# A change to a kernel

A Trainium2 kernel in raw Bass. Each change is traced through the code before it is run; then its result is given, and at the end why.

## The inputs

From the reference program:

~~~python
D_MODEL = 1024
BATCH = 1
SEQ = 512
DEPTH = 2
N_EVEN = (DEPTH + 1) // 2
N_ODD = DEPTH // 2
HGRN_HEADS = 4
HGRN_DK = 128
HGRN_DV = 128
HGRN_QK_WIDTH = HGRN_HEADS * HGRN_DK
HGRN_V_WIDTH = HGRN_HEADS * HGRN_DV
HGRN_CHUNK = 32
S5_WIDTH = D_MODEL // 2
S5_GROUP = 16
S5_GROUPS = S5_WIDTH // S5_GROUP
S5_STATE = 64
EVEN_PROJ = 2 * HGRN_QK_WIDTH + 2 * HGRN_V_WIDTH + S5_WIDTH
EVEN_MIX = HGRN_V_WIDTH + S5_WIDTH
GDN_HEADS = 8
GDN_DK = 128
GDN_DV = 128
GDN_QK = GDN_HEADS * GDN_DK
GDN_V = GDN_HEADS * GDN_DV
GDN_CONV = 4
GDN_CHUNK = 64
ODD_PROJ = 2 * GDN_QK + 2 * GDN_V + 2 * GDN_HEADS
PEER_HEADS = 8
PEER_NKEYS = 128
PEER_EXPERTS = PEER_NKEYS * PEER_NKEYS
PEER_DKEY = 256
PEER_DHALF = PEER_DKEY // 2
PEER_TOPK = 16
PEER_BLOCK = 128
RMS_EPS = 1e-6
L2_EPS = 1e-6
kernel_name = 'hybrid_hgrn2_s5_gdn_peer'
~~~

The reference program's inputs, by name, type and shape:

~~~text
x: float32 [1, 512, 1024]
norm_mix_w: float32 [2, 1024]
norm_ffn_w: float32 [2, 1024]
norm_out_w: float32 [1024]
ev_in_w: float32 [1, 1024, 2560]
ev_out_w: float32 [1, 1024, 1024]
hgrn_lb: float32 [2, 512]
hgrn_gn_w: float32 [1, 128]
s5_a_re: float32 [1, 32, 64]
s5_a_im: float32 [1, 32, 64]
s5_log_dt: float32 [1, 32]
s5_b_re: float32 [1, 32, 64, 16]
s5_b_im: float32 [1, 32, 64, 16]
s5_c_re: float32 [1, 32, 16, 64]
s5_c_im: float32 [1, 32, 16, 64]
s5_d: float32 [1, 32, 16]
s5_glu_w: float32 [1, 512, 512]
od_in_w: float32 [1, 1024, 4112]
od_out_w: float32 [1, 1024, 1024]
gdn_conv_w: float32 [1, 4, 3072]
gdn_a_log: float32 [1, 8]
gdn_dt_bias: float32 [1, 8]
gdn_gn_w: float32 [1, 128]
peer_wq: float32 [2, 1024, 2048]
peer_sub_keys: float32 [2, 2, 128, 128]
peer_u: float32 [2, 16384, 1024]
peer_v: float32 [2, 16384, 1024]
~~~

## The kernel

This version passes the check below. Parts that the changes do not touch are left out, as marked.

~~~python
import math
from contextlib import ExitStack
import concourse.bass as bass
from concourse import mybir
F32 = mybir.dt.float32
I32 = mybir.dt.int32
U32 = mybir.dt.uint32
ALU = mybir.AluOpType
ACT = mybir.ActivationFunctionType
AX = mybir.AxisListType
P = 128
D = 1024
# ... lines 13 to 22 left out
TOPK = 16
# ... lines 24 to 31 left out
NS = 8
NS_LONG = 15
PAIRS = 4
HEADS = PH * TT
GT = 2 * P
ROUNDS = 2 * HEADS
ROUTE_SLOT = 11
NSLOT = 4
SMALL = [("norm_w", 5 * DC), ("s5_are", ST), ("s5_aim", ST), ("s5_ldt", ST), ("s5_d", 4),
         ("lb", 8), ("gn", 2), ("conv", 96), ("ab", 16), ("ba_w", DC * 16), ("keys", 4 * NK)]
SMALL_AT = {}
_at = 0
for _n, _w in SMALL:
    SMALL_AT[_n] = (_at, _w)
    _at += _w
NSMALL = _at
ARENA = 42888
class Chain:
    def __init__(self, eng, sem):
        self.eng, self.sem, self.base, self.k = eng, sem, 0, 0
    def link(self, ins):
        self.k += 1
        ins.then_inc(self.sem, 1)
        self.eng.wait_ge(self.sem, self.base + self.k)
def query_at(gi, q):
    r = (-2, 11, 30, 46)[gi] + q
    return 16 * r + (8 if r == 0 else 5 if r % 8 == 0 and r > 0 else 2)
def head_in_at(g, hd):
    return 13 + 25 * hd if g else (-167, -152, -119, -107)[hd]
def head_at(g, hd):
    return head_in_at(1, hd) + 5 if g else (-139, -132, -112, -100)[hd]
def state_at(g, st):
    return 6 + 7 * st if g else 4 * st - 134
def proj_at(g, x):
    if x[0] != "u":
        return head_in_at(g, x[0]) + 3 * x[1]
    return 1 + 3 * x[1] if g else (-170, -155, -128, -123)[x[1]]
PROJ = [("u", i) for i in range(4)] + [(hd, j) for hd in range(HG) for j in range(4)]
PROJ_N = {(g, x): 20 * g + n for g in range(2) for n, x in enumerate(sorted(PROJ, key=lambda x: proj_at(g, x)))}
def mixed_at(g):
    return state_at(g, ST) + 2
def first_at(m):
    return 16 * (17, 33)[m]
def spread(part):
    raw, at, by = SPREAD[part]
    return lambda t: at + (t - raw) * by
SPREAD = {"even": (1, 8, 1.05), 0: (16 * 17, 16 * 16, 1.08), 1: (16 * 33, 16 * 32, 1.11)}
def back_at(m, p):
    return first_at(m) + 32 + 6 * m + 34 * p
def front_at(m, p):
    return back_at(m, p - 1) + 7 if p else first_at(m) + 11 + 6 * m
def z_at(m, c):
    if m == 0:
        return back_at(0, 3) + (14 + 1.5 * c if c < 3 else 35 + 1.5 * (c - 3))
    return first_at(1) + 11 + (1.5 * c if c < 4 else 9 + 2.5 * (c - 4))
def z_banks(m):
    return (0, 1, 2, 3) if m else (0, 1, 0, 1)
def gated(n):
    return n if n <= 4 else n + 4
def front_step(p):
    return 3 if p else 2.5
def out_at(gi):
    return (0, 126, z_at(0, DC) + 2, back_at(1, 3) + 34)[gi]
LONG_FROM = 46 * TOPK
def slot_of(at):
    return at % NS if at < LONG_FROM else (at - LONG_FROM) % NS_LONG
SLOT_BEFORE, SLOT_USE = {}, {}
_uses = {}
for _i in range(ROUNDS * TOPK):
    _held = _uses.setdefault(slot_of(_i), [])
# ... lines 102 to 107 stand in the diff
    return (0, 2.5, 2, 2)[gi]
def out_slot(gi):
    return spread(("even", 0, 1)[gi - 1])
def g_slot(g):
    return spread("even") if g else None
def weight_order():
    todo = []
    for g in range(2):
        for x in PROJ:
            at = x[1] if x[0] == "u" else (8, 4, 12, 16)[x[1]] + x[0]
            todo.append((spread("even")(proj_at(g, x)) if g else proj_at(g, x), 1, "e_mm", PROJ_N[g, x], at))
    for gi in range(4):
        for q in range(PH):
            for c in range(2):
                todo.append((query_at(gi, q) + 1.5 * c, 0, "q_mm", (PH * gi + q) * 2 + c,
                             (28, 84)[gi // 2] + 2 * q + c))
        if gi:
            for c in range(8):
                todo.append((out_slot(gi)(out_at(gi) + out_step(gi) * c), 1, "o_mm", 8 * (gi - 1) + c, (20, 76)[gi // 2] + c))
    for m in range(2):
        for p in range(4):
            for i in range(6):
                todo.append((spread(m)(front_at(m, p) + front_step(p) * i), 1, "m_mm", (4 * m + p) * 6 + i,
                             44 + 8 * (i // 2) + 2 * p + i % 2))
    todo.sort()
    return todo
WROUND = [int(x[0] // TOPK) for x in weight_order()]
WEIGHTS = [x[2:] for x in weight_order()]
WSLOT = {(x[0], x[1]): n for n, x in enumerate(WEIGHTS)}
def side_order():
    todo = [(-10, "q", 0, -1), (-9, "sc", 0, -1), (-8, "q", 0, -2), (-7, "sc", 0, -2), (-6, "x", 0, 0), (-5.5, "x", 0, 1),
            (-5, "x", 0, 2), (-4.5, "x", 0, 3), (4.5, "q", 0, 0), (6.7, "sc", 0, 0)]
    for gi in range(4):
        for q in range(PH):
            if gi or q > 1:
                todo += [(query_at(gi, q) + 1.5, "q", gi, q), (query_at(gi, q) + 4.5, "sc", gi, q)]
    for t in range(1, 2 * TT):
        todo += [(rows_at(t, i), "x", t, i) for i in range(4)]
    for t in range(2 * TT):
        todo += [(TOPK * (PH * t + 8) + (2, 3, 4.5)[i], "hy", t, i) for i in range(3)]
    todo.sort()
    return [x[1:] for x in todo]
SIDE = {x: n for n, x in enumerate(side_order())}
SIDE_MM = {}
_n = 0
for _x in SIDE:
    _n += _x[0] != "q"
    SIDE_MM[_x] = _n
def states_before(n):
    return 2 * min(n, 4) + max(n - 4, 0)
class Paced:
    def __init__(self, start, steps, slot=None):
        self.start, self.steps, self.slot = start, steps, slot or (lambda t: t)
        self.due = self.slot(start)
    def upto(self, now):
        while self.due <= now:
            step = next(self.steps, None)
            self.due = math.inf if step is None else self.slot(self.start + step)
def trunk(nc, xT, wall, glu_w, s5_b, s5_bt, s5_c, small, uv_tab, out):
    ctx = ExitStack()
    with ctx:
        def sb(name, shape, dt=F32):
            return ctx.enter_context(nc.sbuf_tensor(name, shape, dt))
        def sem(name):
            return ctx.enter_context(nc.semaphore(name))
# ... lines 173 to 276 left out
        ring = region(9728, NS, 2 * D)
        ring_more = region(28160, NS_LONG - NS, 2 * D)
        def pair_row(at, part):
            n = slot_of(at)
            row = ring[:, n, :] if n < NS else ring_more[:, n - NS, :]
            return row[:, D * part:D * part + D]
        def whole_row(at):
            n = slot_of(at)
            return ring[:, n, :] if n < NS else ring_more[:, n - NS, :]
# ... lines 286 to 297 left out
        wdiag = scr[:, 0, :].rearrange("p (b j c) -> p b j c", b=PAIRS, j=2)
# ... lines 299 to 305 left out
        swap, place = sel[:, 0:P], sel[:, P:P + 64]
# ... lines 307 to 315 left out
        def tl(j):
            return slice(P * j, P * j + P)
        def own_tokens(gi):
            return slice(GT * (gi % 2), GT * (gi % 2) + GT)
        def rcol(i, n, dt=F32):
            return cols[:, i:i + n].bitcast(dt) if dt is not F32 else cols[:, i:i + n]
# ... lines 322 to 330 left out
        gate = [rcol(352 + 16 * i, TOPK) for i in range(2)]
        gate_hi = rcol(448, 8)
        dots = [rcol(384 + 16 * i, TOPK) for i in range(2)]
        gelu = [rcol(416 + 16 * i, TOPK) for i in range(2)]
# ... lines 335 to 338 left out
        s = {n: sem(n) for n in (
# ... lines 340 to 347 left out
            "ids_found", "ids_mm", "gate_found", "gate_mm",
            "soft_in", "soft_exp", "ids_ready", "dot_done", "v_free", "gelu_ready", "w_ready",
# ... lines 350 to 364 left out
        def _(sp):
# ... lines 366 to 368 left out
                if n >= NSLOT:
                    before = WEIGHTS[n - NSLOT]
                    sp.wait_ge(s[before[0]], before[1] + 1)
                sp.dma_start(wring[:, n % NSLOT, :, :], wall[WEIGHTS[n][2]]).then_inc(w_arrived[n % NSLOT], 16)
            for n in range(NSLOT):
                load(n)
            sp.dma_start(bw, s5_b).then_inc(s["bc_loaded"], 16)
            sp.dma_start(bT, s5_bt).then_inc(s["bc_loaded"], 16)
            sp.dma_start(cw[:, 0:2], s5_c).then_inc(s["bc_loaded"], 16)
            sp.dma_start(h[:, :, own_tokens(1)], xT[:, :, own_tokens(1)]).then_inc(x_loaded[1], 16)
            sp.dma_start(glu_w2[0], glu_w).then_inc(s["glu_loaded"], 16)
            for c in range(4):
                sp.dma_start(first_w[c], wall[20 + c]).then_inc(s["first_w"], 16)
            for n in range(NSLOT, len(WEIGHTS)):
                if n == 14:
                    sp.wait_ge(s["k0_ready"], 1)
                    for c in range(4, DC):
                        sp.dma_start(first_w[c], wall[20 + c]).then_inc(s["first_w"], 16)
                if WROUND[n] < 0:
                    load(n)
            def store(t):
                sp.wait_ge(s["tile_normed"], t - 1)
                sp.dma_start(out[:, :, P * (t - TT):P * (t - TT) + P], ysq).then_inc(s["out_stored"], 16)
            def load_z(chunks):
                for c in chunks:
                    sp.dma_start(z_w[c], wall[68 + c]).then_inc(s["z_loaded"], 16)
            for r in range(ROUNDS + 1):
                if r == 26:
                    sp.wait_ge(s["qk_mm"], 4)
                    sp.wait_ge(s["qd_ready"], 4)
                    load_z(range(3))
                if r == 27:
                    sp.wait_ge(s["go_done"], 4)
                    sp.wait_ge(s["z_mm"], 3)
                    load_z(range(3, 6))
                    sp.wait_ge(s["mix1_ready"], 4)
                    sp.wait_ge(s["z_loaded"], 96)
                    load_z(range(6, DC))
                if r == 7:
                    sp.wait_ge(s["e_mm"], 40)
                    sp.dma_start(glu_w2[1], glu_w).then_inc(s["glu_loaded"], 16)
                for n in range(NSLOT, len(WEIGHTS)):
                    if WROUND[n] == r:
                        load(n)
                t = (r - 9) // PH
                if r >= 41 and (r - 9) % PH == 0:
                    store(t)
            store(2 * TT - 1)
            sp.wait_ge(s["out_stored"], 16 * TT)
        @block.gpsimd
        def _(pool):
            own = Chain(pool, s["pool_own"])
            pool.memset(ident[:, :], 0.0)
            pool.memset(mean_d[:, :], 1.0 / D)
            pool.memset(mean_h[:, :], 1.0 / P)
            pool.memset(maskc[:, :], 1.0)
            own.link(pool.memset(ones[:, :], 1.0))
            pool.affine_select(out=ident[:, :], in_=ident[:, :], compare_op=ALU.not_equal, fill=1.0, base=0,
                               pattern=[[-1, P]], channel_multiplier=1)
            pool.affine_select(out=maskc[:, :], in_=maskc[:, :], compare_op=ALU.is_ge, fill=0.0, base=0,
                               pattern=[[1, P]], channel_multiplier=-1)
            pool.iota(iota16[:, :], [[1, TOPK]], base=0, channel_multiplier=0,
                      allow_small_or_imprecise_dtypes=True)
            row = scr[:, 0, 0:P].bitcast(I32)
            col = scr[:, 0, P:2 * P].bitcast(I32)
# ... lines 434 to 447 stand in the diff
                    out=whole_row(at), out_offset=None, in_=uv_tab,
                    in_offset=bass.IndirectOffsetOnAxis(ap=ids[g % 2][:, k:k + 1], axis=0)
                ).then_inc(arrived[slot_of(at)], 16)
            for r in range(ROUNDS):
                if r == 14:
                    row = zT[:, 0, 0:P].bitcast(I32)
                    col = zT[:, 0, P:2 * P].bitcast(I32)
                    pool.wait_ge(s["xn_ready"], 2)
                    pool.iota(row, [[0, P]], base=0, channel_multiplier=1)
# ... lines 457 to 462 stand in the diff
                for k in range(DC):
                    if k % 4 == 0:
                        pe.wait_ge(s["sq_ready"], 2 * g + k // 4 + 1)
                    mm = pe.matmul(ps[(2, 6)[g]][:, 0:GT], mean_d[:, :], (halves, halves1)[g][:, k, :], start=(k == 0),
                                   stop=(k == DC - 1))
                mm.then_inc(s["sum_ready"], 1)
            pe.wait_ge(s["const_pool"], 1)
            norm_sum(0)
            def second_norm():
                pe.wait_ge(s["u_ready"], 4)
                norm_sum(1)
                yield 0
            def weights(stream, count, half, o, rhs, first=True):
                n = WSLOT[stream, count]
                if half == 0:
                    pe.wait_ge(w_arrived[n % NSLOT], 16 * (n // NSLOT + 1))
                for k in range(4 * half, 4 * half + 4):
                    mm = pe.matmul(o, wring[:, n % NSLOT, k, :], rhs[k], start=(first and k == 0),
                                   stop=(k == DC - 1), skip_group_check=True)
                if half:
                    mm.then_inc(s[stream], 1)
            side = ps[7]
            def side_free(key):
                if SIDE[key]:
                    pe.wait_ge(s["side_done"], SIDE[key])
            def query(gi, q, c):
                if c == 0:
                    side_free(("q", gi, q))
                    pe.wait_ge(s["xn_ready"], gi + 1)
                for half in range(2):
                    weights("q_mm", (PH * gi + q) * 2 + c, half, side[:, GT * c:GT * c + GT],
                            [xn[:, k, :] for k in range(DC)])
            def scores(gi, q):
                side_free(("sc", gi, q))
                for j in range(4):
                    mm = pe.matmul(side[:, tl(j)], pq[:, j % 2, tl(j // 2)], keys[:, gi // 2, j % 2, :],
                                   start=(j == 0), stop=(j == 3), skip_group_check=True)
                mm.then_inc(s["side_mm"], 1)
            def to_rows(t, i):
                side_free(("x", t, i))
                if t == 0:
                    pe.wait_ge(s["xn_first"], 1)
                else:
                    pe.wait_ge(s["xn_ready"], t // 2 + 1)
                at = P * (t % 2) + 64 * (i // 2)
                for k in range(4):
                    for e in range(2):
                        mm = pe.matmul(side[64 * e:64 * e + 64, tl(k)], xn[:, 4 * (i % 2) + k, at:at + 64], ident[:, :],
                                       start=True, stop=True, skip_group_check=True)
                mm.then_inc(s["side_mm"], 1)
            def swap_ids(g):
                pe.wait_ge(s["ids_found"], g + 1)
                if g:
                    pe.wait_ge(s["ids_ready"], g)
                pe.matmul(ps[6][:, 0:8], swap, exp_a[:, 8:16], start=True, stop=True,
                          skip_group_check=True).then_inc(s["ids_mm"], 1)
            def swap_gates(g):
                pe.wait_ge(s["gate_found"], 2 * g + 1)
                if g:
                    pe.wait_ge(s["gate_found"], 2 * g)
                pe.matmul(ps[6][:, 8:16], swap, gate_hi, start=True, stop=True,
                          skip_group_check=True).then_inc(s["gate_mm"], 1)
            def values(g, b):
                at = g * TOPK + 2 * b
                pe.wait_ge(s["w_ready"], 8 * g + b + 1)
                if b == 0 and g and g % PH == 0:
                    pe.wait_ge(s["y_copied"], g // PH)
                for half in range(2):
                    for j in range(2):
                        mm = pe.matmul(ps[4 + half][64 * j:64 * j + 64, :], wdiag[:, b % PAIRS, j, :],
                                       pair_row(at + j, 1)[:, T * half:T * half + T],
                                       start=(g % PH == 0 and b == 0), stop=False, skip_group_check=True)
                        if half:
                            mm.then_inc(s["v_free"], 1)
# ... lines 537 to 550 left out
            def proj(g, x, half, o):
                weights("e_mm", PROJ_N[g, x], half, o, [hm[:, k, :] for k in range(DC)])
# ... lines 553 to 579 left out
            def states(g):
                side_by_side = 2 if g else 4
                def drive(st):
                    q, jj, n = st // 4, st % 4, ST * g + st
                    r = slice(32 * jj, 32 * jj + 32)
# ... lines 585 to 593 left out
                def drive_two(st):
# ... lines 595 to 602 left out
                    for i in range(2):
                        for e, w in enumerate((baw, bw)):
                            for x in (st, st + 1):
                                r = slice(32 * (x % 4), 32 * (x % 4) + 32)
# ... lines 607 to 656 left out
            def head(g, hd):
# ... lines 658 to 677 left out
                for c in range(8):
                    r = slice(HC * (c % 4), HC * (c % 4) + HC)
# ... lines 680 to 688 left out
                for c in range(0 if g else 1, 8):
                    x = slice(HC * c, HC * c + HC)
# ... lines 691 to 800 left out
            def front(m, p):
                n, step = 4 * m + p, front_step(p)
                for i in range(6):
# ... lines 804 to 815 left out
                    for half in range(2):
                        if half:
                            yield step * i + (1.5 if p else 1)
                        weights("m_mm", 6 * n + i, half, o, [hm[:, k, :] for k in range(DC)])
# ... lines 820 to 849 left out
            def back(m, p):
# ... lines 851 to 857 left out
                for j in range(4):
                    pe.matmul(ps[0][:, tl(j)], beta_c[:, j % 2, hd[j]:hd[j] + 1].to_broadcast([P, P]), ident[:, :],
                              start=(j == 0), stop=(j == 3), skip_group_check=True)
                for j in range(4):
                    mm = pe.matmul(ps[1][:, tl(j)], g_c[:, j % 2, hd[j]:hd[j] + 1].to_broadcast([P, P]), maskc[:, :],
# ... lines 863 to 972 left out
            def out_rows(gi):
# ... lines 974 to 979 left out
                for c in range(DC):
# ... lines 981 to 984 left out
                    for half in range(2):
                        weights("o_mm", 8 * gi - 8 + c, half, ps[c // 2 % 2][:, GT * (c % 2):GT * (c % 2) + GT],
# ... lines 987 to 1028 left out
            for r in range(ROUNDS + 1):
                done = r // PH - 1 if r % PH == 0 and r else None
                for x in range(2 * TOPK):
# ... lines 1032 to 1034 left out
                    if r < ROUNDS and k > 1 and k % 2 == 1:
                        values(r, int(k) // 2 - 1)
                    if k in (2, 3, 4.5) and done is not None:
# ... lines 1038 to 1046 left out
                    if k == 8.5 and r + 1 < ROUNDS:
                        swap_ids(r + 1)
                    if k == 12.5 and r + 1 < ROUNDS:
# ... lines 1050 to 1053 left out
        def _(act):
            own = Chain(act, s["act_own"])
# ... lines 1056 to 1060 left out
            def norm_root(g):
                act.wait_ge(s["sum_ready"], g + 1)
                root = (trt, nrt)[g]
                own.link(act.activation(root, ps[(2, 6)[g]][:, 0:GT], ACT.Ln, bias=eps_col))
# ... lines 1065 to 1083 left out
            def mark(ins):
                own.k += 1
                ins.then_inc(own.sem, 1)
            def settled():
                act.wait_ge(own.sem, own.base + own.k)
# ... lines 1089 to 1106 left out
            def gelus(g, b):
                act.wait_ge(s["dot_done"], g * TOPK + 2 * b + 2)
                act.activation(gelu[g % 2][:, 2 * b:2 * b + 2], dots[g % 2][:, 2 * b:2 * b + 2],
                               ACT.Gelu).then_inc(s["gelu_ready"], 1)
            def y_rows(t):
                act.wait_ge(s["v_free"], (t + 1) * PH * TOPK)
# ... lines 1113 to 1143 left out
            def head_in(g, hd):
                n = 4 * g + hd
                b0, b1 = head_banks(g, hd)
                lo = slice(0, GT)
# ... lines 1148 to 1166 left out
            def head(g, hd):
# ... lines 1168 to 1170 left out
                lo = slice(0, GT)
# ... lines 1172 to 1187 left out
                own.link(act.activation(root, b1[:, lo], ACT.Ln, bias=eps_col))
# ... lines 1189 to 1200 left out
            def first_norm(t):
# ... lines 1202 to 1207 left out
                own.link(act.activation(nrt[:, tl(t)], ps[(3, 5)[t]][:, 0:P], ACT.Ln, bias=eps_col))
# ... lines 1209 to 1231 left out
            def gates_in(m):
# ... lines 1233 to 1238 left out
                own.link(act.activation(gt1, gt1, ACT.Exp, scale=-1.0))
# ... lines 1240 to 1249 left out
            def front(m, p):
                n, step = 4 * m + p, front_step(p)
                for i in range(3):
# ... lines 1253 to 1274 left out
                    own.link(act.activation(conv[i], conv[i], ACT.Silu))
# ... lines 1276 to 1278 left out
                    own.link(act.activation(raw[i][:, 0:T], ps[i][:, :], ACT.Ln, bias=eps_col))
# ... lines 1280 to 1292 left out
            def back(m, p):
                n = 4 * m + p
                hd = [2 * p + j // 2 for j in range(4)]
                for x in (inv, invT):
                    mm = act.activation(tiles4(x), ident[:, :].unsqueeze(1).to_broadcast([P, 4, P]), ACT.Copy)
# ... lines 1298 to 1307 left out
                own.link(mm)
# ... lines 1309 to 1326 left out
                for l in range(1, 7):
# ... lines 1328 to 1330 left out
                    if l == 5:
                        yield 8.5 + 3 * (l - 1)
                        act.wait_ge(s["y_mm"], 6 * n + l)
                        for lo in (0, 64):
                            a, b = slice(lo, lo + 32), slice(lo + 32, lo + 64)
# ... lines 1336 to 1356 left out
                own.link(act.activation(xs, ps[2][:, :], ACT.Ln, bias=eps_col))
                act.activation(xs, xs, ACT.Exp, scale=-0.5).then_inc(s["g_root"], 1)
            def out_rows(gi):
# ... lines 1360 to 1367 left out
                own.link(act.activation(nrt, ps[2][:, 0:GT], ACT.Ln, bias=eps_col))
# ... lines 1369 to 1392 left out
            for r in range(ROUNDS + 1):
                done = r // PH - 1 if r % PH == 0 and r else None
                for x in range(2 * TOPK):
# ... lines 1396 to 1398 left out
                    if r < ROUNDS and k >= 2 and k % 2 == 0:
                        gelus(r, int(k) // 2 - 1)
                    if k == 1 and done is not None:
                        y_rows(done)
                    if k in (2.5, 3.5, 5) and done is not None:
                        finish(done, (2.5, 3.5, 5).index(k))
                    if k == 7.5 and r + 1 < ROUNDS:
# ... lines 1406 to 1418 left out
        def _(dve):
            own = Chain(dve, s["dve_own"])
            link = own.link
            tt, ts = dve.tensor_tensor, dve.tensor_scalar
            stt = dve.scalar_tensor_tensor
# ... lines 1424 to 1437 left out
            def norm_apply(n, root, src, dst, ks):
                for k in ks:
                    m = stt(dst[:, k, :], src[:, k, :], norm_w[:, n, k:k + 1], root, ALU.mult, ALU.mult)
# ... lines 1441 to 1459 left out
            link(stt(t1, t0, -TWO_PI_HI, th, ALU.mult, ALU.add))
            link(stt(t1, t0, -TWO_PI_LO, t1, ALU.mult, ALU.add))
# ... lines 1462 to 1466 left out
            link(tt(place, ident[:, 0:64], ident[:, 64:P], ALU.add))
# ... lines 1468 to 1474 left out
            link(stt(t0, sn_h, -2.0, sn_h, ALU.mult, ALU.mult))
# ... lines 1476 to 1484 left out
            for m in range(8):
                if m:
# ... lines 1487 to 1490 left out
                    link(stt(nsn, pc, 2.0, psn, ALU.mult, ALU.mult))
# ... lines 1492 to 1521 left out
            def spread32(x):
                return x.unsqueeze(2).to_broadcast([P, ST, 32])
# ... lines 1524 to 1546 left out
            for m in range(7):
                w = 1 << m
                cmb = cols[:, 160 + 32 * m:176 + 32 * m].unsqueeze(2).to_broadcast([P, ST, w])
                smb = cols[:, 176 + 32 * m:192 + 32 * m].unsqueeze(2).to_broadcast([P, ST, w])
# ... lines 1551 to 1559 left out
            tt(k0, ps[3][:, :].rearrange("p (q t) -> p q t", q=4), bmask.unsqueeze(1).to_broadcast([P, 4, P]),
               ALU.mult).then_inc(s["k0_ready"], 1)
            def states(g):
                def total(q):
                    dve.wait_ge(s["s5_y"], ST * g + 4 * q + 4)
                    stt(by_pairs(q), by_pairs(q), small_in("s5_d")[:, q:q + 1], heads2(ps[3][:, 0:GT]), ALU.mult,
                        ALU.add).then_inc(s["s5_ysum"], 1)
                for st in range(ST):
                    n, at = ST * g + st, state_at(g, st) - state_at(g, 0)
                    cos = tab_c[:, st, :].unsqueeze(1).to_broadcast([P, 2, P])
                    sin = tab_s[:, st, :].unsqueeze(1).to_broadcast([P, 2, P])
                    z, zy, zb, x = heads2(turn_x), heads2(turn_y), heads2(turn_b), lane(g, st)
                    mag2 = mag[:, st:st + 1].to_broadcast([P, P])
# ... lines 1573 to 1580 left out
                    if g:
                        tt(z_tmp, turn_back[:, st, :], x_last[:, st, 1:2].to_broadcast([P, 2]), ALU.mult)
# ... lines 1583 to 1586 left out
                    if g:
                        stt(z_first, turn_pair[:, st, :], x_last[:, st, 0:1], z_tmp, ALU.mult, ALU.add)
# ... lines 1589 to 1618 left out
            def head(g, hd):
# ... lines 1620 to 1628 left out
                tt(kd.rearrange("p (c l) -> p c l", l=HC), chunks[:, :, HC - 1:HC].to_broadcast([P, 8, HC]), chunks,
# ... lines 1630 to 1632 left out
                stt(Q, Q, HGRN_SCALE, head_att(g, hd), ALU.mult, ALU.mult)
# ... lines 1634 to 1639 left out
                tt(heads2(head_att(g, hd)), heads2(b0[:, 0:GT]), mask32[:, :].unsqueeze(1).to_broadcast([P, 2, P]),
                   ALU.mult).then_inc(s["hg_attm"], 1)
                for c in range(7 if g else 8):
# ... lines 1643 to 1650 left out
                    if c or g:
                        mm = stt(new, old, totH[:, hd, c:c + 1], ds, ALU.mult, ALU.add)
# ... lines 1653 to 1659 left out
                mark(stt(key, b0[:, 0:GT], gn_col[:, 0:1], ke, ALU.mult, ALU.mult))
# ... lines 1661 to 1683 left out
            def mark(ins):
                own.k += 1
                ins.then_inc(own.sem, 1)
            def settled():
                dve.wait_ge(own.sem, own.base + own.k)
            def route(g):
                keyed = sc[:, g % (2 * PH), :].rearrange("p (c k) -> p c k", c=2)
                dve.wait_ge(s["side_done"], SIDE["sc", g // (2 * PH), {0: -1, 1: -2, PH: 0, PH + 1: 0}.get(g, g % PH)] + 1)
# ... lines 1692 to 1709 left out
                mark(tt(cand.rearrange("p (a b) -> p a b", a=TOPK),
                        top_v[:, 0, :].unsqueeze(2).to_broadcast([P, TOPK, TOPK]),
                        top_v[:, 1, :].unsqueeze(1).to_broadcast([P, TOPK, TOPK]), ALU.add))
# ... lines 1713 to 1721 left out
                mark(dve.match_replace(cand, sel_v[:, 0:8], cand, LOWEST))
                yield
                settled()
                dve.max(sel_v[:, 8:16], cand).then_inc(s["soft_in"], 1)
                yield
                dve.wait_ge(s["soft_in"], g + 1)
                mark(dve.max_index(sel_p[:, 8:16], sel_v[:, 8:16], cand))
                yield
                settled()
                ts(sel_a, sel_p, 4, None, ALU.logical_shift_right)
                mark(ts(sel_b, sel_p, TOPK - 1, None, ALU.bitwise_and))
                yield
                settled()
                dve.tensor_copy(pos_a, sel_a)
                mark(dve.tensor_copy(pos_b, sel_b))
                yield
                settled()
                both = ((hot, pos_a, exp_a, 0), (hot2, pos_b, exp_b, 1))
                for at, pos, _, _ in both:
                    m = tt(at, pos.unsqueeze(2).to_broadcast([P, TOPK, TOPK]),
                           iota16[:, :].unsqueeze(1).to_broadcast([P, TOPK, TOPK]), ALU.is_equal)
                mark(m)
                yield
                settled()
                for at, _, _, c in both:
                    m = tt(at, at, top_f[:, c, :].unsqueeze(1).to_broadcast([P, TOPK, TOPK]), ALU.mult)
                mark(m)
                yield
                settled()
                for at, _, dst, _ in both:
                    m = dve.tensor_reduce(dst, at, AX.X, ALU.add)
                mark(m)
                yield
                settled()
                stt(exp_a, exp_a, float(NK), exp_b, ALU.mult, ALU.add).then_inc(s["ids_found"], 1)
                yield
                dve.wait_ge(s["ids_found"], g + 1)
                for hf in range(2):
                    ts(own_half(ids[g % 2], hf), exp_a[64 * hf:64 * hf + 64, 0:8], float(g // HEADS * E), None, ALU.add)
            def gates(g):
                dve.wait_ge(s["soft_exp"], g + 1)
                mark(dve.reciprocal(soft_s, soft_s))
                settled()
                if g:
                    dve.wait_ge(s["gate_mm"], g)
                for hf in range(2):
                    r = slice(64 * hf, 64 * hf + 64)
                    ts(own_half(gate[g % 2], hf), soft_e[r, 0:8], soft_s[r, :], None, ALU.mult)
                ts(gate_hi, soft_e[:, 8:16], soft_s, None, ALU.mult).then_inc(s["gate_found"], 1)
            def gates_across(g):
                dve.wait_ge(s["gate_mm"], g + 1)
                for hf in range(2):
                    m = dve.tensor_copy(other_half(gate[g % 2], hf), ps[6][64 * hf:64 * hf + 64, 8:16])
                m.then_inc(s["gate_found"], 1)
            def ids_across(g):
                dve.wait_ge(s["ids_mm"], g + 1)
                for hf in range(2):
                    m = ts(other_half(ids[g % 2], hf), ps[6][64 * hf:64 * hf + 64, 0:8], float(g // HEADS * E), None,
                           ALU.add)
                m.then_inc(s["ids_ready"], 1)
            def dot(g, k):
                at = g * TOPK + k
                if g % PH == 0 and k < 2:
                    dve.wait_ge(s["side_done"], SIDE["x", g // PH, 2 * k + 1] + 1)
                dve.wait_ge(arrived[slot_of(at)], 16 * SLOT_USE[at])
# ... lines 1787 to 1802 stand in the diff
                if t < TT:
                    m, n, root, src, dst = t // 2, 2, trt, h[:, :, own_tokens(t // 2)], hm
                    if m:
                        dve.wait_ge(s["z_mm"], 8)
                else:
                    n, root, src, dst = 4, trt[:, tl(t % 2)], h[:, :, tl(t % TT)], ysq
                for i in range(4):
                    m = norm_apply(n, root, src, dst, (2 * i, 2 * i + 1))
                    if i < 3:
                        yield 7 + i
                m.then_inc(s["tile_normed"], 1)
            def masks():
                at = [zT[:, i // 2, P * (i % 2):P * (i % 2) + P] for i in range(7)]
                row, col, xr, sh = (x.bitcast(U32) for x in at[0:4])
                up, dn, shf = at[4:7]
                dve.wait_ge(s["const_pool"], 3)
                tt(up, row, col, ALU.is_lt)
                mark(tt(xr, row, col, ALU.bitwise_xor))
                yield 1
                tt(dn, row, col, ALU.is_gt)
                dve.memset(tails, 0.0)
                mark(ts(lowm[:, :], maskc[:, :], -1.0, 1.0e30, ALU.add, ALU.mult))
                for l in range(7):
                    yield 2 + 3 * l
                    settled()
                    mark(ts(sh, xr, l, None, ALU.logical_shift_right))
                    yield 3 + 3 * l
                    settled()
                    mark(ts(shf, sh, 1, None, ALU.is_equal))
                    yield 4 + 3 * l
                    settled()
                    tt(maskl[:, 0, l, :], shf, dn, ALU.mult)
                    m = tt(maskl[:, 1, l, :], shf, up, ALU.mult)
                    if l < 6:
                        mark(m)
                m.then_inc(s["masks_built"], 1)
                yield 24
                dve.wait_ge(s["masks_built"], 2)
                dve.wait_ge(s["s5_trig_exp"], 5)
                ts(na, na, -1.0, None, ALU.mult).then_inc(s["na_ready"], 1)
            def gates_in(m):
                yield 12
                dve.wait_ge(s["beta_ready"], m + 1)
                a_in = ps[2][:, 0:32].rearrange("p (t x) -> p t x", t=2)[:, :, GH:2 * GH]
                mark(tt(gt0, a_in, small_in("ab")[:, GH:2 * GH].unsqueeze(1).to_broadcast([P, 2, GH]), ALU.add))
                settled()
                stt(gt1, gt0, -1.0, gt0, ALU.mult, ALU.max).then_inc(s["a_abs"], 1)
                mark(ts(gt0, gt0, 0.0, None, ALU.max))
                yield 13.5
                dve.wait_ge(s["a_ln"], m + 1)
                dve.wait_ge(s["na_ready"], 1)
                settled()
                mark(tt(gt0, gt0, gt1, ALU.add))
                settled()
                tt(g_c, gt0, na.unsqueeze(1).to_broadcast([P, 2, GH]), ALU.mult).then_inc(s["gcol_ready"], 1)
                yield 16.5
                dve.wait_ge(s["cols_exp"], m + 1)
                tt(tail_c, ps[3][:, 16:32].rearrange("p (t h) -> p t h", t=2), dec_c, ALU.subtract)
                tt(kbe_c, kbe_c, beta_c, ALU.mult).then_inc(s["scale_cols"], 1)
            def front(m, p):
                n, step = 4 * m + p, front_step(p)
                for i in range(3):
                    for j in (2, 1, 0):
                        yield step * (2 * i + 2) + 2 - j / 2
                        if j == 2:
                            dve.wait_ge(s["raw_ready"], 3 * n + i + 1)
                        else:
                            settled()
                        for e in range(2):
                            o = heads2(conv[i])[:, e, :]
                            mm = stt(o, raw_in(i)[:, e, j:j + GT], conv_w[:, GH * i + 2 * p + e, j:j + 1], o, ALU.mult,
# ... lines 1874 to 1877 left out
                    if i < 2:
                        yield step * (2 * i + 2) + 6
                        dve.wait_ge(s["l2_root"], 2 * n + i + 1)
                        stt(conv[i], raw[i][:, 0:T], (GDN_SCALE, 1.0)[i], conv[i], ALU.mult,
                            ALU.mult).then_inc(s["l2_done"], 1)
            def update(dst, mask, src):
                return dve.copy_predicated(tiles4(dst), mask.bitcast(U32).unsqueeze(1).to_broadcast([P, 4, P]),
                                           tiles4(src))
            def back(m, p):
# ... lines 1887 to 1897 left out
                stt(negA, ps[0][:, :], -1.0, lmT, ALU.mult, ALU.mult).then_inc(s["negA_ready"], 1)
# ... lines 1899 to 1911 left out
                for t in range(2 - m):
                    yield 30.5 if t else 27.5 + m
                    dve.wait_ge(s["gds_mm"], states_before(n) + t + 1)
                    for e in range(2):
                        x, ds = gstate[:, 2 * p + e, :], ps[2][:, tl(2 + e)]
                        if m or t:
                            dve.wait_ge(s["gs_ready"], states_before(n) if t == 0 else states_before(n) + 1)
                            mm = stt(x, x, tot_c[:, t, 2 * p + e:2 * p + e + 1], ds, ALU.mult, ALU.add)
                        else:
                            mm = dve.tensor_copy(x, ds)
                    mm.then_inc(s["gs_ready"], 1)
                yield 33 + m / 2
                dve.wait_ge(s["g_root"], n + 1)
                z = zT[:, 2 * p:2 * p + 2, :]
                if m:
                    mark(stt(xs, ps[3][:, :], gn_col[:, 1:2], xs, ALU.mult, ALU.mult))
                    settled()
                    dve.wait_ge(s["z_done"], n + 1)
                    tt(z, heads2(xs), z, ALU.mult).then_inc(s["mix1_ready"], 1)
                else:
                    stt(z, heads2(ps[3][:, :]), gn_col[:, 1:2], heads2(xs), ALU.mult,
                        ALU.mult).then_inc(s["mix1_ready"], 1)
            def z_in(m):
                for i in range(4):
                    yield max(z_at(0, 2 * i + 1) + 2, back_at(0, 3) + 33.5) - z_at(0, 0)
                    dve.wait_ge(s["z_done"], i + 1)
                    dve.wait_ge(s["mix1_ready"], 4 + i)
                    z = zT[:, 2 * i:2 * i + 2, :]
                    tt(z, z, heads2(z_gate[i % 2]), ALU.mult).then_inc(s["mix1_ready"], 1)
            def out_rows(gi):
                z = out_step(gi)
                for i in range(4):
                    yield 2 * z * i + z + 2
                    dve.wait_ge(s["o_mm"], 8 * gi + 2 * i - 6)
                    x = h[:, 2 * i:2 * i + 2, own_tokens(gi)]
                    tt(x, x, heads2(ps[i % 2][:, :]), ALU.add).then_inc(s["out_added"], 1)
                yield 8 * z + 6.5
                dve.wait_ge(s["h_root"], gi + 2)
                dve.wait_ge(s["out_added"], 4 * gi + 4)
                dve.wait_ge(s["side_done"], SIDE["x", 2 * gi - 1, 1] + 1)
                for i in range(4):
                    mm = norm_apply((1, 3)[gi // 2], nrt, h[:, :, own_tokens(gi)], xn, (2 * i, 2 * i + 1))
                    if i < 3:
                        yield 8 * z + 7.5 + i
                mm.then_inc(s["xn_ready"], 1)
            paced = [Paced(state_at(g, 0), states(g), g_slot(g)) for g in range(2)]
            paced += [Paced(head_at(g, hd), head(g, hd), g_slot(g)) for g in range(2) for hd in range(HG)]
            paced += [Paced(mixed_at(g), glu(g), g_slot(g)) for g in range(2)]
            paced += [Paced(14 * TOPK + 2, masks())]
            paced += [Paced(TOPK * (PH * t + 8), tile_done(t)) for t in (1, 3, 4, 5, 6)]
            paced += [Paced(first_at(m), gates_in(m), spread(m)) for m in range(2)]
            paced += [Paced(z_at(m, 0), z_in(m), spread(m)) for m in range(1)]
            paced += [Paced(back_at(m, p), back(m, p), spread(m)) for m in range(2) for p in range(4)]
            paced += [Paced(front_at(m, p), front(m, p), spread(m)) for m in range(2) for p in range(4)]
            paced += [Paced(out_at(gi), out_rows(gi), out_slot(gi)) for gi in range(1, 4)]
            for x in range(-360, 0):
                for part in paced:
                    part.upto(x / 2)
            first_added(0)
            first_apply(0)
            for _ in route(0):
                pass
            ids_across(0)
            first_added(1)
            gates(0)
            nxt = route(1)
            for _ in range(6):
# ... lines 1979 to 1988 stand in the diff
                        first_apply(1)
                        gates_across(0)
                    for part in paced:
                        part.upto(TOPK * r + k)
                    if k == 8:
                        for _ in nxt:
                            pass
                    if k == (ROUTE_SLOT if r else 14):
                        nxt = route(r + 2) if r + 2 < ROUNDS else iter(())
                    next(nxt, None)
                    if k % 2 == 0:
                        next(nxt, None)
                    if r + 1 < ROUNDS and k == 9:
                        ids_across(r + 1)
                    if r + 1 < ROUNDS and k == 10:
                        gates(r + 1)
                    if r + 1 < ROUNDS and k == 14:
                        gates_across(r + 1)
                    for part in paced:
                        part.upto(TOPK * r + k + 0.5)
            for _ in tile_done(2 * TT - 1):
                pass
def host_layout(i):
    import numpy as np
    f = {k: np.asarray(v) for k, v in i.items()}
    def chunks(w):
        k, n = w.shape
        return w.reshape(k // P, P, n // P, P).transpose(2, 1, 0, 3)
    def rows(w, c):
        return np.moveaxis(w.reshape((c, P) + w.shape[1:]), 0, 1)
    ev = f["ev_in_w"][0]
    ev = np.concatenate([ev[:, 2048:2560], ev[:, 0:2048]], axis=1)
    od = f["od_in_w"][0]
    wall = np.concatenate([chunks(w) for w in (ev, f["ev_out_w"][0], f["peer_wq"][0], od[:, 0:4096],
                                               f["od_out_w"][0], f["peer_wq"][1])])
    norm = np.concatenate([f["norm_mix_w"][0:1], f["norm_ffn_w"][0:1], f["norm_mix_w"][1:2],
                           f["norm_ffn_w"][1:2], f["norm_out_w"][None]])
    b = np.zeros((4, 2, 16, 2, 4, 2, 64), np.float32)
    c = np.zeros((2, 64, 2, ST, 2, 16), np.float32)
    for n, (bn, cn) in enumerate((("s5_b_re", "s5_c_re"), ("s5_b_im", "s5_c_im"))):
        bb = f[bn][0].reshape(4, 4, 2, 64, 16)
        cc = f[cn][0].reshape(ST, 2, 16, 64)
        for g in range(2):
            b[:, g, :, n, :, g, :] = bb[:, :, g].transpose(1, 3, 0, 2)
            c[g, :, n, :, g, :] = cc[:, g].transpose(2, 0, 1)
    ab = np.tile(np.concatenate([f["gdn_a_log"][0], f["gdn_dt_bias"][0]]), (P, 1))
    parts = {
        "norm_w": norm.reshape(5, DC, P).transpose(2, 0, 1),
        "s5_are": f["s5_a_re"][0].reshape(ST, P).T,
        "s5_aim": f["s5_a_im"][0].reshape(ST, P).T,
        "s5_ldt": np.repeat(f["s5_log_dt"][0], 64).reshape(ST, P).T,
        "s5_d": f["s5_d"][0].reshape(4, P).T,
        "lb": f["hgrn_lb"].reshape(2, 4, P).transpose(2, 0, 1),
        "gn": np.stack([f["hgrn_gn_w"][0], f["gdn_gn_w"][0]], axis=1),
        "conv": f["gdn_conv_w"][0].reshape(4, 24, P).transpose(2, 1, 0),
        "ab": ab,
        "ba_w": rows(od[:, 4096:4112], DC),
        "keys": f["peer_sub_keys"].transpose(3, 0, 1, 2),
    }
    small = np.concatenate([parts[n].reshape(P, w) for n, w in SMALL], axis=1)
    return {
        "xT": rows(f["x"][0].T, DC), "wall": wall, "glu_w": rows(f["s5_glu_w"][0], 4),
        "s5_b": b.reshape(P, 2, 4, P), "s5_bt": b.reshape(P, 2, 4, P).transpose(3, 1, 2, 0), "s5_c": c.reshape(P, 2, ST, 32), "small": small,
        "uv_tab": np.concatenate([f["peer_u"].reshape(2 * E, D), f["peer_v"].reshape(2 * E, D)], axis=1),
    }
def kernel(**inputs):
# ... lines 2055 to 2058 left out
    arrays = {n: np.ascontiguousarray(a) for n, a in host_layout(inputs).items()}
    args = [nc.dram_tensor(n, a.shape, mybir.dt.from_np(a.dtype), kind="ExternalInput").ap()
            for n, a in arrays.items()]
# ... lines 2062 to 2066 left out
~~~

## The check

Each version is built for the chip and then run in the instruction-level simulator with its race detector on. The run must end, and the outputs must be finite and agree with the reference within bounds. A version can fail by a data race, a semaphore race, a deadlock, NaN or inf, wrong values, a read of memory that it has not written, or a refusal by the build. The simulator fills memory that was never written with NaN and refuses most reads of bytes that still belong to an earlier tile.

## Change 1, to the kernel above

~~~diff
--- before.py
+++ after.py
@@ -102,6 +102,9 @@
     SLOT_BEFORE[_i] = _held[-1] if _held else None
     SLOT_USE[_i] = len(_held) + 1
     _held.append(_i)
+DIAG_AT = {}
+for _p in range(ROUNDS * TOPK // 2):
+    DIAG_AT.setdefault(min(2 * _p + NS - 1, ROUNDS * TOPK), []).append(_p)
 def rows_at(t, i):
     return TOPK * PH * t + (-1, -0.5, 0.5, 1)[i]
 def out_step(gi):
@@ -434,14 +437,27 @@
             pool.iota(row, [[0, P]], base=0, channel_multiplier=1)
             pool.iota(col, [[1, P]], base=0, channel_multiplier=0).then_inc(s["const_pool"], 1)
             pool.memset(lanes0, 0.0).then_inc(s["const_pool"], 1)
+            def diagonals(g, b):
+                two = slice(2 * b, 2 * b + 2)
+                pool.wait_ge(s["gelu_ready"], 8 * g + b + 1)
+                if b == 0:
+                    pool.wait_ge(s["gate_found"], 2 * g + 2)
+                if 8 * g + b >= PAIRS:
+                    pool.wait_ge(s["v_free"], 2 * (8 * g + b - PAIRS) + 2)
+                own.link(pool.tensor_tensor(gelu[g % 2][:, two], gelu[g % 2][:, two], gate[g % 2][:, two], ALU.mult))
+                pool.tensor_tensor(wdiag[:, b % PAIRS, :, :], place.unsqueeze(1).to_broadcast([P, 2, 64]),
+                                   gelu[g % 2][:, two].unsqueeze(2).to_broadcast([P, 2, 64]),
+                                   ALU.mult).then_inc(s["w_ready"], 1)
             def gather(g, k):
                 at = g * TOPK + k
                 if k == 0:
                     pool.wait_ge(s["ids_ready"], g + 1)
                     if g == 0:
                         pool.wait_ge(s["first_mm"], 4)
-                if at == LONG_FROM:
+                if at == LONG_FROM + NS:
                     pool.wait_ge(s["xn_ready"], 4)
+                for p in DIAG_AT.get(at, ()):
+                    diagonals(p // 8, p % 8)
                 if SLOT_BEFORE[at] is not None:
                     pool.wait_ge(s["v_free"], SLOT_BEFORE[at] // 2 * 2 + 2)
                 pool.indirect_dma_start(
@@ -457,6 +473,8 @@
                     pool.iota(col, [[1, P]], base=0, channel_multiplier=0).then_inc(s["const_pool"], 1)
                 for k in range(TOPK):
                     gather(r, k)
+            for p in DIAG_AT[ROUNDS * TOPK]:
+                diagonals(p // 8, p % 8)
         @block.tensor
         def _(pe):
             def norm_sum(g):
@@ -1787,16 +1805,6 @@
                 u = pair_row(at, 0)
                 dve.tensor_tensor_reduce(u, u, xrep[:, k % 2, :], 1.0, 0.0, ALU.mult, ALU.add,
                                          dots[g % 2][:, k:k + 1]).then_inc(s["dot_done"], 1)
-            def weights(g, b):
-                dve.wait_ge(s["gelu_ready"], 8 * g + b + 1)
-                if b == 0:
-                    dve.wait_ge(s["gate_found"], 2 * g + 2)
-                if 8 * g + b >= PAIRS:
-                    dve.wait_ge(s["v_free"], 2 * (8 * g + b - PAIRS) + 2)
-                for n in (2 * b, 2 * b + 1):
-                    m = stt(wdiag[:, b % PAIRS, n % 2, :], place, gelu[g % 2][:, n:n + 1],
-                            gate[g % 2][:, n:n + 1].to_broadcast([P, 64]), ALU.mult, ALU.mult)
-                m.then_inc(s["w_ready"], 1)
             def tile_done(t):
                 yield 6
                 dve.wait_ge(s["tile_root"], t + 1)
@@ -1979,10 +1987,6 @@
                 next(nxt)
             for r in range(ROUNDS + 1):
                 for k in range(TOPK):
-                    if r and k == 0:
-                        weights(r - 1, 7)
-                    if r < ROUNDS and k >= 2 and k % 2 == 0:
-                        weights(r, k // 2 - 1)
                     if r < ROUNDS:
                         dot(r, k)
                     if r == 0 and k == 0:
~~~

### Trace

1. The hunks, in order.
 - Host table: `DIAG_AT` maps a gather index to the pairs whose diagonals precede it.
 - Pool: new `diagonals(g, b)` waits on `gelu_ready`, `gate_found` and `v_free`. It writes `gelu` in place and `wdiag`, reads `gate` and `place`, and increments `pool_own` and `w_ready`.
 - `gather`: the `xn_ready` wait of 4 moves from `LONG_FROM` to `LONG_FROM + NS`, and the diagonals are called before the slot wait.
 - Pool tail: the remaining diagonals follow the last gather.
 - DVE: `weights` and its two call sites go, and with them DVE's waits on `gelu_ready`, `gate_found` and `v_free`.

2. The table by hand. With PH = 8 and TT = 4, HEADS is 32, ROUNDS 64, and there are 1024 rows, so 512 pairs. Pair p goes before gather 2p+7: pair 0 before 7, pair 364 before 735, pair 508 before 1023. Pairs 509, 510 and 511 give 1025 to 1029, cut to 1024, which the new tail loop issues. All 512 appear once and ascending, so `w_ready` reaches 512, the last value that `values(63, 7)` asks for.

3. Can Pool block on itself through the ring? With eight slots gather `at` waits for the pair of `at - 8`. Gather 2p+8 needs `v_free` 2p+2, that is `values` of pair p, which needs `w_ready` p+1; diagonals p went out before gather 2p+7. Gather 2p+7 reuses slot row 2p-1, pair p-1, also already issued. For p = 0, gather 8 needs pair 0, issued before gather 7. From 736 on there are 15 slots and the dependency is older. Closed. Diagonals p itself needs dots 2p and 2p+1, whose gathers came earlier, and `v_free` 2(p-4)+2, an older pair.

4. Round boundaries. Diagonals (r,5), (r,6), (r,7) go before gathers 16(r+1)+1, +3 and +5, so behind gather (r+1,0), which waits `ids_ready` r+2. That comes from `ids_across(r+1)` in DVE round r at k = 9, which needs `swap_ids(r+1)` at PE time 8.5. PE has by then only `values` b = 0 to 2 behind it; b = 5 comes at 13. DVE at k = 9 needs gather 16r+9, which stands behind the diagonals of (r,1) and, in the eight-slot ring, needs pair (r,0). Nothing in this chain needs b = 5. The `gate_found` 2g+2 wait at b = 0 is met by `gates_across(g)` in round g-1, k = 14, whose `swap_gates` is at PE 12.5. For g = 0 it is in round 0 at k = 0, after dot 0, while Pool waits before gather 7. Closed.

5. Other Pool waits now standing in front of diagonals. At r = 14 (gather 224) Pool waits `xn_ready` 2, with pairs 109 to 111 behind it. `out_rows(1)` ends at 126 + 30.5 = 156.5, spread to 8 + 155.5·1.05 = 171.3, well before PE reaches pair 109 at about 221. Closed.

6. The moved wait. Slots from 736 are `(at - 736) % 15`: 736 to 743 use slots 0 to 7, in `ring`; 744 is the first in `ring_more`, slot 8. So `LONG_FROM + NS` = 744 is the first access to that region, and 736 to 743 still wait for rows 728 to 735 through `SLOT_BEFORE`. Does 744 hang? `out_rows(3)` starts at 668 + 34 = 702, and its last step is at 702 + 26.5 = 728.5, spread to 512 + 200.5·1.11 = 734.6. DVE emits it after dot 735. Pairs behind the wait start at 369, PE time 741; pairs up to 368 are issued. PE work that DVE needs by 734.6 is paced before it. Closed on the printed pacing; left-out bodies cannot be checked further.

7. Operands. `wdiag[:, b % PAIRS, :, :]` is [P,2,64]; `place` and the `gelu` pair broadcast to the same shape. All are SBUF, fp32, with no PSUM, which the Trainium skill's GPSIMD page forbids Pool. `place` is written by DVE's `link(tt(place, ...))` in setup; Pool reads it after `gelu_ready`, which follows `dot_done`, which follows that on DVE. The product is `place·(gelu·gate)`, the same up to rounding.

8. Pool read after write. `gelu` is written, then read by the next Pool instruction. The same page says consecutive Pool instructions are no barrier between cores. `own.link` waits for `pool_own` in between, so the order is explicit. `wdiag` is read only by PE after `w_ready`, attached to the producing instruction. Its reuse four pairs on waits for `v_free` 2(p-4)+2; `values` increments twice per pair, so the last matmul of that pair is covered.

9. Is `gate[g % 2]` overwritten while Pool still reads it? `gates(g+2)` runs in DVE round g+1 at k = 10, formerly on the same engine as the reader. In the 15-slot ring, dot (g+1,10) proves by `v_free` only row 16g+11, pair (g,5), so that count does not cover pair 7. But diagonals (g,7) stand before gather (g+1,5), and the only instruction reading `gate` is the linked one: Pool waits for its completion before issuing later gathers. Dot (g+1,10) waits `arrived` for gather (g+1,10), issued after that. Ordered.

10. Are `gelu` and `dots` safe at reuse two rounds later? ACT rewrites `gelu` (g+2,b) after `dot_done`, hence after gather 16(g+2)+2b+1, which needs `v_free` at least 15 rows back, still far beyond pair (g,b); that implies `w_ready` of the pair, so the second product is done. DVE no longer waits `gelu_ready`, yet dot (g+2,k) follows a gather issued after Pool waited for ACT's read of `dots` in round g. Ordered.

11. Does gather reuse still wait for DVE's dot on the row? `v_free` implies `w_ready`, then `gelu_ready`, then `dot_done` of both rows. Closed.

12. What else leaned on DVE's removed waits? DVE still learns of PE and ACT through `arrived`, some seven rows later than before. The printed pairs carry their own waits: `exp_a` by `ids_mm`, `gate_hi` by `gate_mm`, `soft_e` by `soft_exp`, bank 6 by `gate_found`. `wdiag` lies over `scr[:, 0, :]`, and its first writer changes engine; DVE's setup use precedes dot 1, and the pair-0 wait covers that. Other users of `scr` are left out.

13. Semaphores. `w_ready` has a single incrementer, Pool, replacing DVE; the others keep theirs and all waits are monotone. `pool_own` continues the chain's count.

14. Weighing. No failure follows from the printed lines. The riskiest new access is Pool's read of `gate` against `gates(g+2)`, closed by `own.link` before gather (g+1,5). The remaining doubt is hidden users of `scr` or orderings that the removed waits gave. The forecast is a pass.

Verdict before the run: it passes the check (chance of passing: 83 in 100).

### Result

The version passed the check. It also gave the right result on a Trainium2 chip.

## Why change 1 passed

A near version deadlocked:

~~~text
DeadlockException: Deadlock detected!
simulate(): machine quiescent with 45 timeline(s) still parked — deadlock:
  core 0 I-13835: parked on SemWait { wait: SyncWait { sync_type: semaphore, id: 175, ant_name: Some("w_ready"), wait_mode: sem_ge_imm, wait_value: Some(370), wait_reg: None }, receive_overhead_ns: 29 }
  core 0 I-17254: parked on SemWait { wait: SyncWait { sync_type: semaphore, id: 162, ant_name: Some("side_mm"), wait_mode: sem_ge_imm, wait_value: Some(65), wait_reg: None }, receive_overhead_ns: 4 }
[cut]
~~~

From that version to this one:

~~~diff
--- before.py
+++ after.py
@@ -104,7 +104,6 @@
     _held.append(_i)
 DIAG_AT = {}
-_next = {_b: _i for _i, _b in SLOT_BEFORE.items() if _b is not None}
 for _p in range(ROUNDS * TOPK // 2):
-    DIAG_AT.setdefault(_next.get(2 * _p, ROUNDS * TOPK + 1) - 1, []).append(_p)
+    DIAG_AT.setdefault(min(2 * _p + NS - 1, ROUNDS * TOPK), []).append(_p)
 def rows_at(t, i):
     return TOPK * PH * t + (-1, -0.5, 0.5, 1)[i]
~~~

The narrow place is the ring's growth. A pair's diagonals must reach Pool's queue before any Pool wait that needs PE to get past that pair. `DIAG_AT.setdefault(min(2 * _p + NS - 1, ROUNDS * TOPK), []).append(_p)` keeps pair p before gather 2p+7 up to pair 508, whatever the ring length; the last three pairs follow the last gather.

The near version placed each pair by its slot's next use. Row 738 sits in slot 2 of the longer ring and is next reused by gather 753, so pair 369 went before gather 752. That gather has k = 0 and first waits `ids_ready` 48. `ids_across(47)` supplies it after `swap_ids(47)`, which PE issues in round 46 at 8.5. PE is stopped earlier, at 5, in `values(46, 1)`, waiting for `w_ready` 370: the printed I-13835. The `side_mm` 65 wait is likely downstream.

Here pair 369 goes before gather 745. Behind the `ids_ready` 48 wait stand only pairs from 373, that is (46,5), which PE wants at 13, after `swap_ids(47)`. The rule is from the code: a queue that runs in order must not wait, ahead of an instruction, for something that needs that instruction. The message prints PE's side of it, the wait for `w_ready` 370; Pool's wait is not among the printed lines.

The trace in hindsight. The forecast was right. Step 4 decided it, with step 6 for the wait at gather 744. Step 14 called the `gate` read riskiest; the near run points to the round boundary.

Step 3, "From 736 on there are 15 slots and the dependency is older": gathers 736 to 743 still look back 8 rows; step 6 has this. Step 5, "156.5" and "171.3": the last yield is 29.5, giving 155.5 and 170.2. Step 6, "728.5", "734.6", "after dot 735": 727.5, 733.4, after dot 733. Step 10, "at least 15 rows back": 8 rows up to gather 743. Step 12, "some seven rows later than before": `weights` of pair p stood before dot 2p+2 and its diagonals stand before gather 2p+7, so DVE learns of `gelu_ready` five rows later. Each conclusion stands.

Step 12 rested on left-out `scr` users, and step 6's pacing on left-out bodies; the pass settles both for the simulator, and the chip run gave the right result.

To carry over. When work moves onto an in-order queue that also issues gathers, check at each round boundary and ring-size change that it stands ahead of any wait whose supplier needs that work, rather than placing it by slot reuse alone.
